# A change to a kernel

A Trainium2 kernel in Tile. Each change is traced through the code before it is run; then its result is given, and at the end why.

## The inputs

From the reference program:

~~~python
D_MODEL = 1024
BATCH = 1
SEQ = 1024
DEPTH = 1
DEC_BATCH = 1
DEC_SEQ = 32
PAST_LEN = 256
CHUNK = 64
N_BRANCH = 4
W_BR = D_MODEL
W_A = W_BR
W_B = W_BR
W_C = W_BR
H_D = 8
DK = D_MODEL // H_D
DV = W_BR // H_D
W_QK = H_D * DK
W_D = H_D * DV
K_A = 3
K_B = 4
H_B = 8
BW_B = W_B // H_B
K_C = 31
K_D = 4
LRU_C = 8.0
ALPHA = (2 * DEPTH) ** 0.25
BETA_INIT = (8 * DEPTH) ** -0.25
LN_EPS = 1e-5
RMS_EPS = 1e-6
L2_EPS = 1e-6
OFF_A = 0
OFF_B = OFF_A + 4 * W_A
OFF_C = OFF_B + 2 * W_B
OFF_D = OFF_C + 3 * W_C
OFF_DZ = OFF_D + 2 * W_QK + W_D
OFF_DA = OFF_DZ + W_D
OFF_DB = OFF_DA + H_D
OFF_G = OFF_DB + H_D
N_IN = OFF_G + N_BRANCH * D_MODEL
kernel_name = 'hybrid_streaming_encoder_step'
f32 = jnp.float32
_first_inputs = setup_inputs
_narrow_inputs = setup_inputs
~~~

The reference program's inputs, by name, type and shape:

~~~text
x_prompt: float32 [1, 1024, 1024]
x_sample: float32 [1, 32, 1024]
state_conv_a: float32 [1, 1, 2, 1024]
state_conv_b: float32 [1, 1, 3, 1024]
state_lru: float32 [1, 1, 1024]
state_conv_c: float32 [1, 1, 30, 1024]
state_conv_d: float32 [1, 1, 3, 3072]
state_delta: float32 [1, 1, 8, 128, 128]
ln_in_g: float32 [1024]
ln_in_b: float32 [1024]
w_in: float32 [1, 1024, 17424]
b_gate: float32 [1, 4, 1024]
a_conv_w: float32 [1, 3, 1024]
b_conv_w: float32 [1, 4, 1024]
b_conv_b: float32 [1, 1024]
b_wx: float32 [1, 8, 128, 128]
b_bx: float32 [1, 8, 128]
b_wa: float32 [1, 8, 128, 128]
b_ba: float32 [1, 8, 128]
b_lambda: float32 [1, 1024]
c_conv_w: float32 [1, 31, 1024]
c_conv_b: float32 [1, 1024]
c_ln_g: float32 [1, 1024]
c_ln_b: float32 [1, 1024]
d_conv_w: float32 [1, 4, 3072]
d_a_log: float32 [1, 8]
d_dt_bias: float32 [1, 8]
d_norm_g: float32 [1, 128]
w_branch: float32 [1, 4, 1024, 1024]
w_out: float32 [1, 1024, 1024]
ln_g: float32 [1, 1024]
ln_b: float32 [1, 1024]
~~~

## The kernel

This version passes the check below. Parts that the changes do not touch are left out, as marked.

~~~python
from contextlib import ExitStack
import numpy as np
import concourse.bass as bass
import concourse.tile as tile
from concourse import mybir
from concourse._compat import with_exitstack
F32 = mybir.dt.float32
F32R = mybir.dt.float32r
AF = mybir.ActivationFunctionType
OP = mybir.AluOpType
PSUM = bass.MemoryType.PSUM
DRAM = bass.MemoryType.DRAM
D = 1024
KT = 8
TP = 1024
TS = 32
T = TP + TS
NCH = 3
# ... lines 19 to 31 left out
M_A, M_B, M_C, M_D, M_DZ, M_G, M_AB = 0, 32, 48, 72, 96, 104, 136
NM = 137
_COLS = [("ln_in_g", 8, 1), ("ln_in_b", 8, 1), ("a_w", 8, 3), ("b_w", 8, 4), ("b_b", 8, 1), ("bx", 8, 1),
         ("ba", 8, 1), ("lam", 8, 1), ("c_w", 8, 31), ("c_b", 8, 1), ("c_g", 8, 1), ("c_bb", 8, 1),
         ("d_w", 24, 4), ("d_g", 1, 1), ("bg", 32, 1), ("lru", 8, 1), ("h_a", 8, 2), ("h_b", 8, 3), ("h_d", 24, 3)]
COL = {}
NCOL = 0
for _n, _t, _k in _COLS:
    COL[_n] = (NCOL, _k)
    NCOL += _t * _k
@with_exitstack
def encoder_step(ctx: ExitStack, tc: tile.TileContext, I, O):
# ... lines 44 to 57 stand in the diff
    def bcast(src, n, m):
        return bass.AP(tensor=src.tensor, offset=src.offset, ap=[[0, 128], [m, n], [1, m]])
    def col(name, t, i=0):
        c0, k = COL[name]
        j = c0 + t * k + i
        return cols[:, j:j + 1]
    def colr(name, t):
        c0, k = COL[name]
        return cols[:, c0 + t * k:c0 + (t + 1) * k]
    st_a = const.tile([128, 2, 8, 2], F32)
    st_b = const.tile([128, 2, 8, 3], F32)
    st_d = const.tile([128, 2, 24, 3], F32)
    st_c = const.tile([128, 9, 8, 6], F32)
    st_l = const.tile([128, 2, 8], F32)
    xh = xpool.tile([128, KT, T], F32R)
    xl = xpool.tile([128, KT, T], F32R)
    d_x = dram.tile([9, 128, D], F32)
    d_gc = dram.tile([72, 128], F32)
    d_ab = dram.tile([128, 4096], F32)
    d_x2 = dram.tile([64, 4096], F32)
    d_yt = dram.tile([128, 4096], F32)
# ... lines 79 to 96 stand in the diff
    early_chunks = [(0, 256), (256, 256), (512, 256), (768, 288)]
    queues = {}
    PARTS = 3
    class Queue:
        def __init__(self, rate, phase):
            self.rate, self.phase, self.acc, self.items = rate / PARTS, phase, phase, []
        def step(self):
            if not self.items:
                self.acc = self.phase
                return
            self.acc += self.rate
            while self.acc >= 0.999 and self.items:
                self.acc -= 1.0
                if next(self.items[0], self) is self:
                    self.items.pop(0)
        def drain(self):
            while self.items:
                for _ in self.items.pop(0):
                    pass
    def queue(name, rate, phase=0.0):
        queues[name] = Queue(rate, phase)
        return queues[name]
    def bg():
        for q in queues.values():
            q.step()
    def wsplit(src, p=None):
        p = p or wpool
        raw = wpool.tile([128, KT, 128], F32, name="wr")
        sp.dma_start(raw, src)
        hi = p.tile([128, KT, 128], F32R, name="wh", bufs=2 if p is wpool else 3)
        act.copy(hi, raw)
        lo = p.tile([128, KT, 128], F32R, name="wl", bufs=2 if p is wpool else 3)
        dve.tensor_sub(lo, raw, hi.bitcast(F32))
        return hi, lo
    def wsplit_ab(src, p=None):
        raw = wpool.tile([128, KT, 128], F32, name="wr")
        sp.dma_start(raw, src)
        hi = wpool.tile([128, KT, 128], F32R, name="wh")
# ... lines 135 to 137 left out
    class Job:
        def __init__(self, src, evict, done=None, rhs=None, split=wsplit, before=None, kouter=False):
            self.src, self.evict, self.done, self.rhs, self.split = src, evict, done, rhs or XR, split
            self.before, self.kouter, self.w, self.bg = before, kouter, None, False
        def load(self, p=None):
            if self.w is None:
                self.w = self.split(self.src, p)
        def products(self):
            hi, lo = self.w
            if lo is None:
# ... lines 148 to 154 stand in the diff
                if n % KT == KT - 1 and n < len(todo) - 1 and self.bg:
                    bg()
            self.evict(c, ps[:, :c[1]])
# ... lines 158 to 164 stand in the diff
                    pe.matmul(ps[:, :c[1]], lhsT=w[:, k, :], rhs=r(k)[:, cs(c)], start=(n == 0), stop=(n == len(todo) - 1))
            for ps, c in zip(pss, chunks):
                self.evict(c, ps[:, :c[1]])
    XR = (lambda k: xh[:, k, :], lambda k: xl[:, k, :])
    def run(jobs, after=None):
        for i, j in enumerate(jobs):
            j.load()
            nxt = jobs[i + 1] if i + 1 < len(jobs) else after
            if nxt is not None:
                nxt.load()
            if j.before:
                j.before()
            if j.kouter:
                j.all_chunks()
            else:
                j.bg = True
                for c in chunks:
                    j.chunk(c)
            if j.done:
                j.done()
    def layer_stats(small, xt, r):
        st = small.tile([128, 2, 6], F32, name="bnst")
        for i in range(2):
            dve.bn_stats(st[r, i], xt[r, i * 512:(i + 1) * 512])
        mv = small.tile([128, 2], F32, name="mv")
        dve.bn_aggr(mv[r], st[r])
        rs = small.tile([128, 1], F32, name="rs")
# ... lines 192 to 200 left out
    def pieces(c):
        return ((0, c[1], 0),) if sum(c) < T else ((0, c[1] - TS, 0), (c[1] - TS, TS, 1))
    def pad_tile(K1, hist, p, name):
        t = p.tile([128, 1116 if K1 == 30 else 1062], F32, name=name, bufs=2)
        pool.memset(t[:, 0:K1], 0.0)
        if K1 == 30:
            sp.dma_start(t[:, K1 + 1024:2 * K1 + 1024], hist)
        else:
            pool.tensor_copy(t[:, K1 + 1024:2 * K1 + 1024], hist)
        return t
    def pad_at(t, K1, c, o, n, late):
        a = c[0] + o + K1 * (1 + late)
        return t[:, a:a + n]
    def new_state(dst, i, t, K1):
        pool.tensor_copy(dst[:, 0, i, :], t[:, 1024:1024 + K1])
        pool.tensor_copy(dst[:, 1, i, :], t[:, 1056 + K1:1056 + 2 * K1])
    def conv(pad, K, name, ci, out, bias, acc):
        K1 = K - 1
        W = 1056 + K1
        acc = acc[:, 0:W]
        act.activation(acc, pad[:, 0:W], AF.Identity, scale=col(name, ci, 0), bias=bias)
        for i in range(1, K1):
            yield
            dve.scalar_tensor_tensor(acc, pad[:, i:i + W], col(name, ci, i), acc, op0=OP.mult, op1=OP.add)
        yield
        for a, o, n in ((0, 0, 1024), (K1 + 1024, 1024, 32)):
            dve.scalar_tensor_tensor(out[:, o:o + n], pad[:, a + K1:a + K1 + n], col(name, ci, K1), acc[:, a:a + n], op0=OP.mult, op1=OP.add)
    def short(pad, K, name, ci, out, then):
# ... lines 229 to 236 stand in the diff
    p1 = p1c.enter_context(tc.tile_pool(name="p1", bufs=2))
    sm = p1c.enter_context(tc.tile_pool(name="sm", bufs=1))
    tri = sm.tile([128, 2, 128], F32)
    upper, ones = tri[:, 0], tri[:, 1]
    def softplus(out, x, shape):
        t, s, z = (sm.tile(shape, F32, name=n) for n in ("sp_t", "sp_s", "sp_z"))
        act.activation(t, x, AF.Abs)
        act.activation(t, t, AF.Exp, scale=-1.0)
        dve.tensor_scalar(s, t, 2.0, None, op0=OP.add)
# ... lines 246 to 255 left out
    def ab_job():
        def evict(c, ps):
            if c[0] == 0:
                abT[0] = ev()
            act.copy(abT[0][:32, cs(c)], ps[0:32])
# ... lines 261 to 265 left out
    def decays():
# ... lines 267 to 270 left out
        ps = aux([128, 9, 32])
        for t in range(9):
            L, ts = tok(t)
# ... lines 274 to 285 left out
        ps = aux([128, 2, 9, 8])
# ... lines 287 to 298 left out
        ps = aux([128, 2, 128])
# ... lines 300 to 306 left out
    def qkv_job(j, h, early=False):
        i = j * 8 + h
        s = {}
        def evict(c, ps):
            if c[0] == 0:
                s["p"] = pad_tile(3, colr("h_d", i), wk if early else p1, "padc" if early else "pad")
            for o, n, late in pieces(c):
                act.copy(pad_at(s["p"], 3, c, o, n, late), ps[:, o:o + n])
        def done():
            new_state(st_d, i, s["p"], 3)
            o = ev()
            def then():
                qkv_t[j, h] = o
                if j == 2:
                    for i in (1, 0, 2):
                        act.activation(qkv_t[i, h], qkv_t[i, h], AF.Silu)
                    qa.items.append(gdn_a(h))
            qt.items.append(short(s["p"], 4, "d_w", i, o, then))
# ... lines 325 to 327 left out
    def gt(name, bufs=1):
        return POOL[-1].tile([128, 4, 128], F32, name=name, bufs=bufs)
    POOL = []
    stage = ExitStack()
    def next_stage(name):
        stage.close()
        POOL.append(stage.enter_context(tc.tile_pool(name=name, bufs=1)))
# ... lines 335 to 337 left out
        for _ in range(3 if h == 0 else 0):
# ... lines 339 to 346 left out
        def put(name, t, c0, n, L, p=128):
# ... lines 348 to 351 left out
        for c0, n, L in groups:
# ... lines 353 to 373 left out
        for c0, n, L in groups:
# ... lines 375 to 427 left out
        P = a.shape[0]
# ... lines 429 to 442 left out
        a = POOL[-1].tile([128, 64, 64], F32, name="ba")
        x = POOL[-1].tile([128, 64, 64], F32, name="bx")
# ... lines 445 to 457 left out
        qu.rate = 0.3 / PARTS
# ... lines 459 to 462 left out
        tmp = POOL[-1].tile([128, 256], F32, name="st")[:8]
# ... lines 464 to 470 left out
    XY = []
# ... lines 472 to 476 left out
    def load_g(name, hg, c, bufs, p=128, L=128):
# ... lines 478 to 480 left out
    def inverses(hg):
        for c in range(8):
            while len(inv_t) >= 2:
                yield
            X, Y = next_xy()
            lo, up = slice(0, 64), slice(64, 128)
            src = d_yt.rearrange("(k h c) (i j) -> c k i h j", k=2, h=8, c=8, i=64)
# ... lines 488 to 490 left out
            A = POOL[-1].tile([128, 4, 64], F32, name="l_a")
# ... lines 492 to 497 left out
            Q = POOL[-1].tile([128, 4, 64], F32, name="Q")
# ... lines 499 to 506 left out
    def inverses_s():
        for hg in range(2):
            while len(inv_t) >= 2:
                yield
            _, Y = next_xy()
            src = d_yts.rearrange("h (i j) -> i h j", h=8, i=32)
# ... lines 513 to 515 left out
    def states(hg, chunks):
# ... lines 517 to 519 left out
        for c in chunks:
            L, ts = tok(c)
# ... lines 522 to 526 left out
            hs = slice(hg * 4, hg * 4 + 4)
# ... lines 528 to 540 left out
            Y = inv_t[hg, c]
# ... lines 542 to 571 left out
            dve.scalar_tensor_tensor(f[:L, 1], f[:L, 0], 1.0 / 128, eq[:L, c, hs], op0=OP.mult, op1=OP.add)
            act.activation(f[:L, 1], f[:L, 1], AF.Sqrt)
            dve.reciprocal(f[:L, 2], f[:L, 1])
            dve.tensor_mul(o[:L], o[:L], bc(f[:L, 2]))
            for _ in range(3):
                yield
            ps = aux()
            for h in range(4):
# ... lines 580 to 588 stand in the diff
                s["s"] = ev()
# ... lines 590 to 595 stand in the diff
        def done():
# ... lines 597 to 611 stand in the diff
            ps = aux()
            for j in range(n):
                pe.transpose(ps[:L, j, :], out[:, tok(t0 + j)[1]], ident)
# ... lines 615 to 630 stand in the diff
        dve.tensor_mul(w, w, mv[:, :, 1])
        dve.tensor_scalar(w, w, -0.5, 1.5, op0=OP.mult, op1=OP.add)
        dve.tensor_mul(mr[:, 1], rs, w)
        yield
        yield
        ps = aux([128, 128])
        pe.transpose(ps[:18], mr.rearrange("p a b -> p (a b)"), ident)
# ... lines 638 to 671 stand in the diff
                s["x"] = ev()
# ... lines 673 to 704 stand in the diff
        def load_x(t):
            X0[t] = p0.tile([128, D], F32, name="xt", bufs=4)
            sp.dma_start(X0[t][:tok(t)[0]], I["x_prompt"][tok(t)[1], :] if t < 8 else I["x_sample"])
        def norm_x(t):
            L, ts = tok(t)
            if t + 2 < 9:
                load_x(t + 2)
            xt = X0[t]
            mu, rs = layer_stats(p0, xt, slice(0, L))
            dve.tensor_scalar(xt[:L], xt[:L], mu, rs, op0=OP.subtract, op1=OP.mult)
        def turn_x(t):
            L, ts = tok(t)
            xt = X0[t]
            for hf in range(2):
# ... lines 719 to 730 left out
                if hf:
                    dve.tensor_copy(xh[:, ks, ts], z[:, :, :L])
                else:
                    act.copy(xh[:, ks, ts], z[:, :, :L])
                (dve if t < 2 and hf else pool).tensor_tensor(xl[:, ks, ts], z[:, :, :L], xh[:, ks, ts].bitcast(F32), op=OP.subtract)
            if t < 2:
                for _ in range(4):
                    pe.matmul(warm[:, 0:128], lhsT=xt[:, 0:128], rhs=ident, start=True, stop=True)
            sp.dma_start(d_x[t, :L], xt[:L])
        load_x(0)
# ... lines 741 to 747 stand in the diff
            turn_x(t)
            first[t].load()
        sp.dma_start(rows, bcast(I["rows"], 2, 8))
        sp.dma_start(tri, I["tri"][:, 1:3])
        ahead = {(0, 0): 2, (0, 2): 3, (1, 0): 4, (1, 2): 5, (2, 0): 6, (2, 2): 7, (2, 3): 8}
        for n, c in enumerate(early_chunks):
            for i, j in enumerate(first):
                j.load(p0)
# ... lines 756 to 761 left out
        for j in first:
            j.done()
            if j is first[1]:
                qt.drain()
        qt.rate = 3 / PARTS
    gp = p1c.enter_context(tc.tile_pool(name="gp", bufs=1))
    for b in range(2):
        XY.append((gp.tile([128, 4, 64], F32, name=f"x{b}"), gp.tile([128, 4, 128], F32, name=f"y{b}")))
        pool.memset(XY[b][1], 0.0)
    p1c.enter_context(stage)
    next_stage("ga")
    jobs = []
    for h in range(1, 8):
        jobs += [qkv_job(j, h) for j in (1, 0, 2) if (j, h) != (1, 1)]
    def slower():
# ... lines 777 to 805 stand in the diff
    nsp = const.tile([128, 2, 8], F32)
    nlam = sm.tile([128, 8], F32)
    c0 = COL["lam"][0]
    dve.tensor_scalar(nlam, cols[:, c0:c0 + 8], -1.0, None, op0=OP.mult)
# ... lines 810 to 887 stand in the diff
            if prev:
                dve.tensor_add(G[d][:, cs(c)], G[d][:, cs(c)], s["m"][:, cs(c)])
# ... lines 890 to 958 stand in the diff
        src = I[n][i:i + 1]
        sp.dma_start(t, bass.AP(tensor=src.tensor, offset=src.offset, ap=[[0, 128], [1, D]]))
# ... lines 961 to 977 stand in the diff
        parts = [slice(0, 512), slice(512, D)] if t == 7 else [slice(0, D)]
        for p in parts:
            dve.scalar_tensor_tensor(y[r, p], y[r, p], mu, go[r, p], op0=OP.subtract, op1=OP.mult)
        for p in parts:
            dve.scalar_tensor_tensor(y[r, p], y[r, p], rs, bo[r, p], op0=OP.mult, op1=OP.add)
            sp.dma_start(out[:, p], y[r, p])
def _tiles(w):
    n = w.shape[1] // 128
# ... lines 986 to 989 left out
def kernel(**inputs):
# ... lines 991 to 995 left out
    w_in = np.concatenate([
        _tiles(w[:, :OFF_DA]), _tiles(w[:, OFF_G:]),
        _tiles(np.concatenate([w[:, OFF_DA:OFF_G], np.zeros((D, 112), f)], axis=1))])
    src = {
# ... lines 1000 to 1013 left out
        "w_branch": np.concatenate([_tiles(a["w_branch"][0, n]) for n in range(4)]),
# ... lines 1015 to 1022 left out
    I = {k: nc.dram_tensor(f"in_{k}", v.shape, F32, kind="ExternalInput").ap() for k, v in arrays.items()}
# ... lines 1024 to 1028 left out
    def state(x, n, k):
        return np.ascontiguousarray(x.reshape(128, n, k).transpose(2, 1, 0).reshape(1, 1, k, n * 128))
    res = [g["y_prompt"][None], g["y_sample"][None]]
# ... lines 1032 to 1036 left out
~~~

## The check

Each version is built for the chip and then run in the instruction-level simulator with its race detector on. The run must end, and the outputs must be finite and agree with the reference within bounds. A version can fail by a data race, a semaphore race, a deadlock, NaN or inf, wrong values, a read of memory that it has not written, or a refusal by the build. The simulator fills memory that was never written with NaN and refuses most reads of bytes that still belong to an earlier tile. Tile gives a tile its slot at its first write; tiles of one tag take their slots in the order in which the code first writes them, while other ready work may be reordered; a deadlock over slots is found when the kernel is built.

## Change 1, to the kernel above

~~~diff
--- before.py
+++ after.py
@@ -44,14 +44,23 @@
     nc = tc.nc
     act, dve, pool, pe, sp = nc.scalar, nc.vector, nc.gpsimd, nc.tensor, nc.sync
     const = ctx.enter_context(tc.tile_pool(name="const", bufs=1))
-    xpool = ctx.enter_context(tc.tile_pool(name="xp", bufs=1))
+    wk = ctx.enter_context(tc.tile_pool(name="wk", bufs=2))
     wpool = ctx.enter_context(tc.tile_pool(name="wp", bufs=2))
-    wk = ctx.enter_context(tc.tile_pool(name="wk", bufs=2))
-    mmp = ctx.enter_context(tc.tile_pool(name="mm", bufs=5, space=PSUM))
-    auxp = ctx.enter_context(tc.tile_pool(name="aux", bufs=3, space=PSUM))
+    evp = ctx.enter_context(tc.tile_pool(name="evp", bufs=6, side="right"))
+    xstack = ctx.enter_context(ExitStack())
+    xpool = xstack.enter_context(tc.tile_pool(name="xp", bufs=1))
+    banks = ctx.enter_context(ExitStack())
+    PS = {}
+    def psum(mm, aux_):
+        banks.close()
+        PS["mm"] = banks.enter_context(tc.tile_pool(name="mm", bufs=mm, space=PSUM))
+        PS["aux"] = banks.enter_context(tc.tile_pool(name="aux", bufs=aux_, space=PSUM))
+    psum(5, 3)
+    def mmt():
+        return PS["mm"].tile([128, 512], F32, name="mm")
     dram = ctx.enter_context(tc.tile_pool(name="scratch", bufs=1, space=DRAM))
     def aux(shape=(128, 4, 128)):
-        return auxp.tile(list(shape), F32, name="aux")
+        return PS["aux"].tile(list(shape), F32, name="aux")
     cols = const.tile([128, NCOL], F32)
     ident = const.tile([128, 128], F32)
     rows = const.tile([128, 2, 8], F32)
@@ -79,18 +88,18 @@
     d_abs = dram.tile([8, 1024], F32)
     d_yts = dram.tile([8, 1024], F32)
     d_a = dram.tile([18, 64, 4, 64], F32)
-    d_zc = dram.tile([8, 128, T], F32)
+    d_t = [dram.tile([8, 128, T], F32, name=f"d_t{n}") for n in range(4)]
+    d_z = [dram.tile([8, 128, T], F32, name=f"d_z{n}") for n in range(4)]
+    d_gate = dram.tile([32, 128, T], F32)
+    d_cp = dram.tile([8, 128, 1116], F32)
+    d_bx = dram.tile([8, 128, T], F32)
     d_g = {n: dram.tile([18, 128, 4, 128], F32, name=f"d_{n}") for n in ("k", "qd", "ke", "r", "pt")}
-    d_o = dram.tile([8, 128, T], F32)
-    d_c = dram.tile([8, 128, T], F32)
     d_mr = dram.tile([18, 128], F32)
-    d_cn = dram.tile([8, 128, T], F32)
-    d_y = dram.tile([8, 128, T], F32)
     d_mix = dram.tile([8, 128, T], F32)
     def tok(t):
         return (128 if t < 8 else TS), slice(t * 128, t * 128 + (128 if t < 8 else TS))
     def ev():
-        return wk.tile([128, T], F32, name="ev", bufs=6)
+        return evp.tile([128, T], F32, name="ev")
     def cs(c):
         return slice(c[0], c[0] + c[1])
     chunks = [(i * CW, CW) for i in range(NCH)]
@@ -148,7 +157,7 @@
                 return ((hi, 0), (hi, 1))
             return ((hi, 0), (hi, 1), (lo, 0))
         def chunk(self, c):
-            ps = mmp.tile([128, 512], F32, name="mm")
+            ps = mmt()
             todo = [(w, self.rhs[r], k) for w, r in self.products() for k in range(KT)]
             for n, (w, r, k) in enumerate(todo):
                 pe.matmul(ps[:, :c[1]], lhsT=w[:, k, :], rhs=r(k)[:, cs(c)], start=(n == 0), stop=(n == len(todo) - 1))
@@ -158,7 +167,7 @@
             if self.bg:
                 bg()
         def all_chunks(self):
-            pss = [mmp.tile([128, 512], F32, name="mm") for _ in range(NCH)]
+            pss = [mmt() for _ in range(NCH)]
             todo = [(w, self.rhs[r], k) for k in range(KT) for w, r in self.products()]
             for n, (w, r, k) in enumerate(todo):
                 for ps, c in zip(pss, chunks):
@@ -229,8 +238,8 @@
         acc = p1.tile([128, 1062], F32, name="acc", bufs=1)
         yield from conv(pad, K, name, ci, out, 0.0, acc)
         then()
-    def short_conv(pad, K, name, ci, out, bias=0.0, p=None, accn="acc"):
-        acc = (p or p1).tile([128, 1062], F32, name=accn, bufs=2 if p else 1)
+    def short_conv(pad, K, name, ci, out, bias=0.0, p=None, accn="accc"):
+        acc = (p or wk).tile([128, 1062], F32, name=accn, bufs=1)
         for _ in conv(pad, K, name, ci, out, bias, acc):
             pass
     p1c = ctx.enter_context(ExitStack())
@@ -580,9 +589,8 @@
                 pe.transpose(ps[:, h, :L], o[:L, h, :], ident[:L, :L])
             oT = gt("oT")
             act.activation(oT[:, :, :L], ps[:, :, :L], AF.Copy, scale=col("d_g", 0))
-            sp.dma_start(d_o[hs, :, ts].rearrange("h p n -> p h n"), oT[:, :, :L])
-    cglu = {}
-    def c_jobs(i):
+            sp.dma_start(d_t[3][hs, :, ts].rearrange("h p n -> p h n"), oT[:, :, :L])
+    def c_jobs(i, later=False):
         s = {}
         def sig(c, ps):
             if c[0] == 0:
@@ -590,6 +598,9 @@
             act.activation(s["s"][:, cs(c)], ps, AF.Sigmoid)
         def glu(c, ps):
             if c[0] == 0:
+                while len(qc.items) > 1:
+                    if next(qc.items[0], qc) is qc:
+                        qc.items.pop(0)
                 s["p"] = pad_tile(30, I["hist_c"][i], wk, "padc")
             for o, n, late in pieces(c):
                 dve.tensor_mul(pad_at(s["p"], 30, c, o, n, late), ps[:, o:o + n], s["s"][:, c[0] + o:c[0] + o + n])
@@ -597,15 +608,24 @@
             p = s["p"]
             sp.dma_start(O["p_conv_c"][i], p[:, 1024:1054])
             sp.dma_start(O["s_conv_c"][i], p[:, 1086:1116])
-            qc.items.append(c_conv(i, p))
+            if later:
+                sp.dma_start(d_cp[i], p)
+            else:
+                qc.items.append(c_conv(i, p))
         return [Job(I["w_in"][M_C + 8 + i], sig), Job(I["w_in"][M_C + i], glu, done)]
-    def c_conv(i, pad):
-        acc = wk.tile([128, 1086], F32, name="accc", bufs=2)
+    def c_conv(i, pad=None):
+        if pad is None:
+            pad = wk.tile([128, 1116], F32, name="padc", bufs=2)
+            sp.dma_start(pad, d_cp[i])
+            yield
+            yield
+            yield
+        acc = wk.tile([128, 1086], F32, name="accc", bufs=1)
         out = ev()
         yield from conv(pad, 31, "c_w", i, out, col("c_b", i), acc)
         yield
         yield
-        sp.dma_start(d_c[i], out)
+        sp.dma_start(d_t[2][i], out)
         for t0, n in ((0, 4), (4, 4), (8, 1)):
             yield
             L = tok(t0)[0]
@@ -615,16 +635,16 @@
             for j in range(n):
                 dve.bn_stats(st_c[:L, t0 + j, i], ps[:L, j, :])
     def stats_c():
-        mv = wk.tile([128, 9, 2], F32, name="mvc")
+        mv = wk.tile([128, 9, 2], F32, name="mvc", bufs=1)
         pool.memset(mv, 0.0)
         for t in range(9):
             L = tok(t)[0]
             dve.bn_aggr(mv[:L, t], st_c[:L, t])
         yield
         dve.tensor_scalar(mv[:, :, 1], mv[:, :, 1], LN_EPS, None, op0=OP.add)
-        rs, w = (wk.tile([128, 9], F32, name=n) for n in ("rsc", "nwc"))
+        rs, w = (wk.tile([128, 9], F32, name=n, bufs=1) for n in ("rsc", "nwc"))
         act.activation(rs, mv[:, :, 1], AF.Sqrt)
-        mr = wk.tile([128, 2, 9], F32, name="mrc")
+        mr = wk.tile([128, 2, 9], F32, name="mrc", bufs=1)
         dve.tensor_copy(mr[:, 0], mv[:, :, 0])
         dve.reciprocal(rs, rs)
         dve.tensor_mul(w, rs, rs)
@@ -638,34 +658,7 @@
         row = ev()[:18, 0:128]
         act.copy(row, ps[:18])
         sp.dma_start(d_mr, row)
-    def norm_c():
-        mu, rs = (wk.tile([128, T], F32, name="padc", bufs=2) for _ in range(2))
-        for i, t in enumerate((mu, rs)):
-            src = d_mr[9 * i:9 * i + 1, 0:1]
-            sp.dma_start(t, bass.AP(tensor=src.tensor, offset=src.offset, ap=[[0, 128], [1, T]]))
-        for k in range(8):
-            x, z = ev(), ev()
-            sp.dma_start(x, d_c[k])
-            sp.dma_start(z, d_zc[k])
-            yield
-            yield
-            dve.tensor_sub(x, x, mu)
-            yield
-            dve.tensor_mul(x, x, rs)
-            act.activation(x, x, AF.Silu, scale=col("c_g", k), bias=col("c_bb", k))
-            yield
-            dve.tensor_mul(x, x, z)
-            sp.dma_start(d_cn[k], x)
-    def zc_jobs(i):
-        s = {}
-        def zz(c, ps):
-            if c[0] == 0:
-                s["z"] = ev()
-            act.activation(s["z"][:, cs(c)], ps, AF.Silu)
-        def done():
-            sp.dma_start(d_zc[i], s["z"])
-        return [Job(I["w_in"][M_C + 16 + i], zz, done)]
-    def a_jobs(i):
+    def a_jobs(i, late=False):
         s = {}
         def xa(c, ps):
             if c[0] == 0:
@@ -673,32 +666,29 @@
             act.copy(s["x"][:, cs(c)], ps)
         def cx(c, ps):
             if c[0] == 0:
-                s["p"] = pad_tile(2, colr("h_a", i), p1, "pad")
-            for o, n, late in pieces(c):
-                dve.tensor_mul(pad_at(s["p"], 2, c, o, n, late), ps[:, o:o + n], s["x"][:, c[0] + o:c[0] + o + n])
+                s["p"] = pad_tile(2, colr("h_a", i), wk if late else p1, "padc" if late else "pad")
+            for o, n, lt in pieces(c):
+                dve.tensor_mul(pad_at(s["p"], 2, c, o, n, lt), ps[:, o:o + n], s["x"][:, c[0] + o:c[0] + o + n])
         def cx_done():
             new_state(st_a, i, s["p"], 2)
             s["y"] = ev()
-            qt.items.append(short(s["p"], 3, "a_w", i, s["y"], lambda: None))
-        def zz(c, ps):
-            if c[0] == 0:
-                s["z"] = ev()
-            act.activation(s["z"][:, cs(c)], ps, AF.Silu)
-        def zz_done():
-            dve.tensor_mul(s["y"], s["y"], s["z"])
+            if late:
+                short_conv(s["p"], 3, "a_w", i, s["y"])
+            else:
+                qt.items.append(short(s["p"], 3, "a_w", i, s["y"], lambda: None))
         def xs(c, ps):
             dve.tensor_mul(s["y"][:, cs(c)], ps, s["y"][:, cs(c)])
         def xs_done():
-            sp.dma_start(d_y[i], s["y"])
-        return [Job(I["w_in"][M_A + 16 + i], xa), Job(I["w_in"][M_A + 8 + i], cx, cx_done),
-                Job(I["w_in"][M_A + 24 + i], zz, zz_done), Job(I["w_in"][M_A + i], xs, xs_done)]
-    qi = queue("inv", 1.0)
-    qs = queue("state", 1.0, 0.67)
+            sp.dma_start(d_t[0][i], s["y"])
+        return [Job(I["w_in"][M_A + 16 + i], xa), Job(I["w_in"][M_A + 8 + i], cx, cx_done), Job(I["w_in"][M_A + i], xs, xs_done)]
+    qi = queue("inv", 1.2)
+    qs = queue("state", 1.2, 0.67)
     qa = queue("gdn_a", 3)
-    qu = queue("base", 1.4)
+    qu = queue("base", 1.7)
     qt = queue("short", 2)
     qc = queue("conv", 1.45)
-    ORDER = "Z0 Z1 Z2 Z3 Z4 Z5 Z6 Z7 A0 A1 A2 C0 A3 C1 A4 C2 A5 C3 A6 C4 A7 C5"
+    ORDER = "A0 A1 C0 A2 C1 A3 C2 A4 C3 A5 C4 C5 C6 C7"
+    N_CONV = 4
     first = [ab_job(), qkv_job(1, 0), qkv_job(0, 0), qkv_job(2, 0, True), qkv_job(1, 1, True)]
     with tc.tile_pool(name="p0", bufs=2) as p0:
         X0 = {}
@@ -741,7 +731,7 @@
         load_x(1)
         sp.dma_start(ident, I["tri"][:, 0])
         sp.dma_start(cols, I["cols"])
-        warm = mmp.tile([128, 512], F32, name="mm")
+        warm = mmt()
         norm_x(0)
         norm_x(1)
         for t in range(2):
@@ -777,29 +767,10 @@
         qt.rate = 2 / PARTS
     jobs[4].before = slower
     for n in ORDER.split():
-        jobs += {"A": a_jobs, "C": c_jobs, "Z": zc_jobs}[n[0]](int(n[1]))
-    def gated(m, i, src):
-        s = {}
-        def before():
-            s["x"] = ev()
-            sp.dma_start(s["x"], src[i])
-        def evict(c, ps):
-            if c[0] == 0:
-                s["z"] = ev()
-            act.activation(s["z"][:, cs(c)], ps, AF.Silu)
-        def done():
-            dve.tensor_mul(s["z"], s["z"], s["x"])
-            put_y(i, s["z"])
-        return Job(I["w_in"][m + i], evict, done, before=before)
-    Y_H, Y_L = [None] * 8, [None] * 8
-    def put_y(i, y):
-        Y_H[i] = yp.tile([128, T], F32R, name=f"yh{i}")
-        Y_L[i] = yp.tile([128, T], F32R, name=f"yl{i}")
-        act.copy(Y_H[i], y)
-        dve.tensor_sub(Y_L[i], y, Y_H[i].bitcast(F32))
-    YR = (lambda k: Y_H[k], lambda k: Y_L[k])
-    zd = [gated(M_DZ, i, d_o) for i in range(8)]
-    run(jobs, zd[0])
+        i = int(n[1])
+        jobs += a_jobs(i) if n[0] == "A" else c_jobs(i, i >= N_CONV)
+    last = a_jobs(6, True) + a_jobs(7, True)
+    run(jobs, last[0])
     for q in (qa, qu, qi, qs):
         while q.items:
             bg()
@@ -810,78 +781,258 @@
     softplus(nsp[:, 0], nlam, [128, 8])
     dve.tensor_scalar(nsp[:, 1], nsp[:, 0], -8.0, None, op0=OP.mult)
     dve.tensor_scalar(nsp[:, 0], nsp[:, 0], -4.0, None, op0=OP.mult)
+    qt.drain()
+    qc.drain()
     p1c.close()
-    def b_jobs(i):
-        s = {}
-        def xb(c, ps):
-            if c[0] == 0:
-                s["p"] = pad_tile(3, colr("h_b", i), wk, "padc")
-            for o, n, late in pieces(c):
-                act.copy(pad_at(s["p"], 3, c, o, n, late), ps[:, o:o + n])
-        def xb_done():
-            new_state(st_b, i, s["p"], 3)
-            xc = s["xc"] = ev()
-            short_conv(s["p"], 4, "b_w", i, xc, col("b_b", i), wk, "accc")
-            s["h"], s["l"] = (wk.tile([128, T], F32R, name="ev", bufs=6) for _ in range(2))
-            act.copy(s["h"], xc)
-            dve.tensor_sub(s["l"], xc, s["h"].bitcast(F32))
-            wr = gwp.tile([128, 2, 128], F32, name="gwr")
-            wh = gwp.tile([128, 2, 128], F32R, name="gwh")
-            wl = gwp.tile([128, 2, 128], F32R, name="gwl")
-            sp.dma_start(wr[:, 0], I["b_wx"][i])
-            sp.dma_start(wr[:, 1], I["b_wa"][i])
-            act.copy(wh, wr)
-            dve.tensor_sub(wl, wr, wh.bitcast(F32))
-            s["w"] = wh, wl
-        def zz(c, ps):
-            if c[0] == 0:
-                s["z"] = ev()
-            act.activation(s["z"][:, cs(c)], ps, AF.Silu)
-        def gates():
-            wh, wl = s["w"]
-            g = s["g"] = wk.tile([128, T], F32, name="padc", bufs=2)
-            gx = s["gx"] = wk.tile([128, T], F32, name="accc", bufs=2)
-            for c in chunks:
-                for t, j, b in ((g, 1, "ba"), (gx, 0, "bx")):
-                    ps = mmp.tile([128, 512], F32, name="mm")
-                    for n, (w, r) in enumerate(((wh, "h"), (wh, "l"), (wl, "h"))):
-                        pe.matmul(ps[:, :c[1]], lhsT=w[:, j, :], rhs=s[r][:, cs(c)], start=(n == 0), stop=(n == 2))
-                    act.activation(t[:, cs(c)], ps[:, :c[1]], AF.Sigmoid, bias=col(b, i))
-                if c is not chunks[-1]:
-                    yield
-            xc = s["xc"]
-            dve.tensor_mul(xc, xc, gx)
-            e = gx
-            act.activation(e, g, AF.Exp, scale=nsp[:, 1, i:i + 1])
-            act.activation(g, g, AF.Tanh, scale=nsp[:, 0, i:i + 1])
-            dve.scalar_tensor_tensor(g, e, 1.0, g, op0=OP.add, op1=OP.mult)
-            a = e
-            dve.tensor_scalar(a, g, 1.0, None, op0=OP.add)
-            dve.scalar_tensor_tensor(g, a, 1.0, g, op0=OP.add, op1=OP.mult)
-            act.activation(g, g, AF.Sqrt, scale=-1.0)
-            dve.tensor_mul(xc, xc, g)
-            h = g
-            dve.tensor_tensor_scan(h[:, 0:TP], a[:, 0:TP], xc[:, 0:TP], 0.0, op0=OP.mult, op1=OP.add)
-            dve.tensor_tensor_scan(h[:, TP:T], a[:, TP:T], xc[:, TP:T], col("lru", i), op0=OP.mult, op1=OP.add)
-            pool.tensor_copy(st_l[:, 0, i:i + 1], h[:, TP - 1:TP])
-            pool.tensor_copy(st_l[:, 1, i:i + 1], h[:, T - 1:T])
-            dve.tensor_mul(h, h, s["z"])
-            put_y(i, h)
-        return [Job(I["w_in"][M_B + i], xb, xb_done), Job(I["w_in"][M_B + 8 + i], zz, lambda: qb.items.append(gates()))]
-    gwp = ctx.enter_context(tc.tile_pool(name="gwp", bufs=1))
-    yp = ctx.enter_context(tc.tile_pool(name="yp", bufs=1))
+    HT = T // 2
+    HC = HT // 2
+    w2c = xstack.enter_context(ExitStack())
+    w2 = w2c.enter_context(tc.tile_pool(name="w2", bufs=1))
+    TH = {j: w2.tile([128, 4, HT], F32R, name=f"th{j}") for j in (1, 2, 4)}
+    TL = {j: w2.tile([128, 4, HT], F32R, name=f"tl{j}") for j in (1, 2, 4)}
+    lo_t, up_t = slice(0, HT), slice(HT, T)
+    def build_t():
+        f = lambda a: a.bitcast(F32)
+        late = []
+        for k in range(4):
+            h11, h12, h21, h22 = (f(xh[:, j, t]) for j, t in ((k, lo_t), (k, up_t), (4 + k, lo_t), (4 + k, up_t)))
+            l11, l12, l21, l22 = (f(xl[:, j, t]) for j, t in ((k, lo_t), (k, up_t), (4 + k, lo_t), (4 + k, up_t)))
+            def split(t, th, tl):
+                act.copy(th, t)
+                dve.tensor_sub(tl, t, f(th))
+            e = ev()
+            t, u = e[:, lo_t], e[:, up_t]
+            dve.tensor_sub(t, h12, h11)
+            dve.tensor_sub(u, l12, l11)
+            yield
+            dve.tensor_add(t, t, u)
+            split(t, TH[1][:, k], TL[1][:, k])
+            yield
+            dve.tensor_sub(u, h22, t)
+            dve.tensor_add(u, u, l22)
+            yield
+            split(u, TH[2][:, k], TL[2][:, k])
+            dve.tensor_sub(t, h21, u)
+            yield
+            dve.tensor_add(t, t, l21)
+            split(t, TH[4][:, k], TL[4][:, k])
+            yield
+            if k % 2 == 0:
+                late.append(ev())
+            e3 = late[-1][:, lo_t if k % 2 == 0 else up_t]
+            dve.tensor_sub(e3, h22, h12)
+            dve.tensor_sub(u, l22, l12)
+            yield
+            dve.tensor_add(e3, e3, u)
+            yield
+        T3.extend((late[k // 2][:, lo_t if k % 2 == 0 else up_t], xh[:, k, up_t], xl[:, k, up_t]) for k in range(4))
+    T3 = []
+    XS = {"11": lambda p, k: (xh, xl)[p][:, k, lo_t], "21": lambda p, k: (xh, xl)[p][:, 4 + k, lo_t],
+          "22": lambda p, k: (xh, xl)[p][:, 4 + k, up_t], "t3": lambda p, k: (xh, xl)[p][:, k, up_t],
+          "t1": lambda p, k: (TH, TL)[p][1][:, k], "t2": lambda p, k: (TH, TL)[p][2][:, k],
+          "t4": lambda p, k: (TH, TL)[p][4][:, k]}
+    class Pair:
+        def __init__(self, sp_, sq_, func, bias, out):
+            self.src, self.func, self.bias, self.out, self.ops = (sp_, sq_), func, bias, out, {}
+        def load(self):
+            self.raw = [wpool.tile([128, KT, 128], F32, name="wr") for _ in range(2)]
+            for t, s in zip(self.raw, self.src):
+                sp.dma_start(t, s)
+        def prep(self):
+            P, Q = self.raw
+            a11, a12, a21, a22 = P[:, 0:4], P[:, 4:8], Q[:, 0:4], Q[:, 4:8]
+            def split(name, src, p, tag):
+                t = p.tile([128, KT, 128], F32R, name=tag)
+                act.copy(t[:, 0:4], src)
+                dve.tensor_sub(t[:, 4:8], src, t[:, 0:4].bitcast(F32))
+                self.ops[name] = t
+            s = w2.tile([128, 4, 128], F32, name="s")
+            dve.tensor_add(s, a21, a22)
+            split("11", a11, wpool, "wh")
+            yield
+            split("t1", s, wpool, "wh")
+            dve.tensor_sub(s, s, a11)
+            yield
+            split("t2", s, wpool, "wl")
+            split("21", a12, wpool, "wl")
+            yield
+            dve.tensor_sub(a12, a12, s)
+            dve.tensor_sub(a21, a11, a21)
+            split("t3", a21, w2, "o3")
+            yield
+            split("t4", a22, w2, "o4")
+            yield
+            split("22", a12, w2, "o2")
+        def run(self, step):
+            res = [ev(), ev()]
+            ps, mu = {}, {}
+            def product(j, name, bank, start, then, stop=False):
+                if start:
+                    ps[bank] = [mmt(), mmt()]
+                w = self.ops[name]
+                for c in range(2):
+                    b = ps[bank][c][:, :HC]
+                    sl = slice(c * HC, (c + 1) * HC)
+                    n = 0
+                    for k in range(4):
+                        for wo, p in ((0, 0), (0, 1), (4, 0)):
+                            pe.matmul(b, lhsT=w[:, wo + k, :], rhs=XS[name](p, k)[:, sl], start=(start and n == 0), stop=(stop and n == 11), skip_group_check=True)
+                            n += 1
+                    then(c, b)
+                    if c == 0:
+                        bg()
+                step(j)
+                bg()
+            def keep(name):
+                def then(c, b):
+                    if c == 0:
+                        mu[name] = w2.tile([128, HT], F32, name="mu", bufs=2)
+                    act.copy(mu[name][:, c * HC:(c + 1) * HC], b)
+                return then
+            def plus(i, half, name):
+                def then(c, b):
+                    a = half * HT + c * HC
+                    dve.tensor_add(res[i][:, a:a + HC], b, mu[name][:, c * HC:(c + 1) * HC])
+                    if c == 1:
+                        half_done(i, half)
+                return then
+            def half_done(i, half):
+                t = res[i][:, half * HT:(half + 1) * HT]
+                if self.func is not None:
+                    act.activation(t, t, self.func, bias=self.bias[i])
+                self.out(i, half, t)
+            def m7(c, b):
+                keep("u2")(c, b)
+                plus(1, 1, "u2")(c, ps["c"][c][:, :HC])
+            def m4(c, b):
+                act.activation(res[1][:, c * HC:(c + 1) * HC], b, self.func or AF.Copy, bias=self.bias[1] if self.func else 0.0)
+                if c == 1:
+                    self.out(1, 0, res[1][:, lo_t])
+            product(1, "11", "a", True, keep("m1"))
+            product(2, "t1", "c", True, lambda c, b: None)
+            product(3, "t2", "a", False, keep("u1"))
+            product(4, "21", "b", True, plus(0, 0, "m1"), True)
+            product(5, "t3", "a", False, m7)
+            product(6, "t4", "a", False, m4, True)
+            product(7, "22", "c", False, plus(0, 1, "u1"), True)
+    def run_pairs(pairs, after):
+        pairs[0].load()
+        for _ in pairs[0].prep():
+            pass
+        split3 = T3.pop
+        for n, p in enumerate(pairs):
+            nxt = pairs[n + 1] if n + 1 < len(pairs) else None
+            nx = pairs[n + 2] if n + 2 < len(pairs) else None
+            if n == 0:
+                if nxt:
+                    nxt.load()
+                for t, th, tl in T3:
+                    act.copy(th, t)
+                    dve.tensor_sub(tl, t, th.bitcast(F32))
+            st = {"now": p.rest if n else None, "nxt": nxt.prep() if nxt else None}
+            def step(j):
+                if j == 1:
+                    if st["now"] is not None:
+                        for _ in st["now"]:
+                            pass
+                    if n and nxt:
+                        nxt.load()
+                elif j >= 3 and nxt:
+                    next(st["nxt"], None)
+                elif j >= 6 and after is not None and nxt is None:
+                    after.load()
+            p.run(step)
+            if nxt:
+                nxt.rest = st["nxt"]
+    def b_mix(i):
+        pad = pad_tile(3, colr("h_b", i), wk, "padc")
+        sp.dma_start(pad[:, 3:1027], d_bx[i][:, 0:TP])
+        sp.dma_start(pad[:, 1030:1062], d_bx[i][:, TP:T])
+        wr = wk.tile([128, 2, 128], F32, name="gwr", bufs=1)
+        wh = wk.tile([128, 2, 128], F32R, name="gwh", bufs=1)
+        wl = wk.tile([128, 2, 128], F32R, name="gwl", bufs=1)
+        sp.dma_start(wr[:, 0], I["b_wx"][i])
+        sp.dma_start(wr[:, 1], I["b_wa"][i])
+        for _ in range(4):
+            yield
+        new_state(st_b, i, pad, 3)
+        xc = ev()
+        acc = wk.tile([128, 1062], F32, name="accc", bufs=1)
+        yield from conv(pad, 4, "b_w", i, xc, col("b_b", i), acc)
+        act.copy(wh, wr)
+        dve.tensor_sub(wl, wr, wh.bitcast(F32))
+        yield
+        xhi, xlo = (evp.tile([128, T], F32R, name="ev") for _ in range(2))
+        act.copy(xhi, xc)
+        dve.tensor_sub(xlo, xc, xhi.bitcast(F32))
+        yield
+        g = wk.tile([128, T], F32, name="padc", bufs=2)
+        gx = wk.tile([128, T], F32, name="accc", bufs=1)
+        for c in chunks:
+            for t, j, b in ((g, 1, "ba"), (gx, 0, "bx")):
+                ps = PS["aux"].tile([128, 512], F32, name="aux")
+                for n, (w, r) in enumerate(((wh, xhi), (wh, xlo), (wl, xhi))):
+                    pe.matmul(ps[:, :c[1]], lhsT=w[:, j, :], rhs=r[:, cs(c)], start=(n == 0), stop=(n == 2))
+                act.activation(t[:, cs(c)], ps[:, :c[1]], AF.Sigmoid, bias=col(b, i))
+            yield
+        dve.tensor_mul(xc, xc, gx)
+        e = gx
+        act.activation(e, g, AF.Exp, scale=nsp[:, 1, i:i + 1])
+        act.activation(g, g, AF.Tanh, scale=nsp[:, 0, i:i + 1])
+        yield
+        dve.scalar_tensor_tensor(g, e, 1.0, g, op0=OP.add, op1=OP.mult)
+        yield
+        a = e
+        dve.tensor_scalar(a, g, 1.0, None, op0=OP.add)
+        dve.scalar_tensor_tensor(g, a, 1.0, g, op0=OP.add, op1=OP.mult)
+        act.activation(g, g, AF.Sqrt, scale=-1.0)
+        yield
+        yield
+        dve.tensor_mul(xc, xc, g)
+        yield
+        h = g
+        dve.tensor_tensor_scan(h[:, 0:TP], a[:, 0:TP], xc[:, 0:TP], 0.0, op0=OP.mult, op1=OP.add)
+        yield
+        dve.tensor_tensor_scan(h[:, TP:T], a[:, TP:T], xc[:, TP:T], col("lru", i), op0=OP.mult, op1=OP.add)
+        pool.tensor_copy(st_l[:, 0, i:i + 1], h[:, TP - 1:TP])
+        pool.tensor_copy(st_l[:, 1, i:i + 1], h[:, T - 1:T])
+        sp.dma_start(d_t[1][i], h)
+    qx = queue("x", 3)
+    qx.items.append(build_t())
+    run(last)
+    qx.drain()
+    psum(6, 2)
+    def pair_of(src, dst, func=None, bias=None, then=None):
+        def out(i, half, t):
+            sp.dma_start(dst[i][:, half * HT:(half + 1) * HT], t)
+            if then and half == 1 and i == 0:
+                then()
+        return Pair(I["w_in"][src], I["w_in"][src + 1], func, bias or [0.0, 0.0], out)
+    def started(i):
+        def then():
+            qm.items.append(b_mix(i))
+            qm.items.append(b_mix(i + 1))
+        return then
+    qm = queue("mix", 0.52 * PARTS)
+    for i in range(N_CONV, 8):
+        qm.items.append(c_conv(i))
+    qm.items.append(stats_c())
+    pairs = [pair_of(M_B + i, d_bx[i:i + 2], then=started(i)) for i in range(0, 8, 2)]
+    for n, m in ((0, M_A + 24), (1, M_B + 8), (2, M_C + 16), (3, M_DZ)):
+        pairs += [pair_of(m + i, d_z[n][i:i + 2], AF.Silu) for i in range(0, 8, 2)]
+    for n in (0, 3, 2, 1):
+        pairs += [pair_of(M_G + n * 8 + d, d_gate[n * 8 + d:n * 8 + d + 2], AF.Sigmoid, [col("bg", n * 8 + d), col("bg", n * 8 + d + 1)])
+                  for d in range(0, 8, 2)]
+    Y_H, Y_L = [None] * 8, [None] * 8
+    YR = (lambda k: Y_H[k], lambda k: Y_L[k])
     G = {}
-    def gate_job(n, d, last):
-        def evict(c, ps):
-            if c[0] == 0:
-                G[d] = ev() if not last or d < 6 else wk.tile([128, T], F32, name="padc", bufs=2)
-            act.activation(G[d][:, cs(c)], ps, AF.Sigmoid, bias=col("bg", n * 8 + d))
-        return Job(I["w_in"][M_G + n * 8 + d], evict)
     def wb_job(n, d, prev, last):
         s = {}
         def before():
+            G[d] = ev() if not last or d < 6 else (g2.tile([128, T], F32, name="g2") if d == 6 else wk.tile([128, T], F32, name="accc", bufs=1))
+            sp.dma_start(G[d], d_gate[n * 8 + d])
             if prev:
-                s["m"] = wk.tile([128, T], F32, name="accc", bufs=2)
+                s["m"] = wk.tile([128, T], F32, name="padc", bufs=2)
                 sp.dma_start(s["m"], d_mix[d])
         def evict(c, ps):
             dve.tensor_mul(G[d][:, cs(c)], ps, G[d][:, cs(c)])
@@ -890,69 +1041,73 @@
         def done():
             if not last:
                 sp.dma_start(d_mix[d], G[d])
-        return Job(I["w_branch"][n * 8 + d], evict, done, rhs=YR, before=before, kouter=last and d == 7)
-    def branch_jobs(n, prev, spread=True, last=False):
-        g = [gate_job(n, d, not spread) for d in range(8)]
-        w = [wb_job(n, d, prev, last) for d in range(8)]
-        if not spread:
-            return g, w
-        r = g[0:2]
-        for d in range(8):
-            r += [w[d]] + g[d + 2:d + 3]
-        return r
-    qb = queue("b", 1)
-    qn = queue("norm", 1.5)
-    jd = branch_jobs(3, False)
-    jb = [j for i in range(8) for j in b_jobs(i)]
-    jbb = branch_jobs(1, True)
-    gc_, wc_ = branch_jobs(2, True, spread=False)
-    ga_, wa_ = branch_jobs(0, True, spread=False, last=True)
-    c67 = c_jobs(6) + c_jobs(7)
-    run(zd, c67[0])
-    run(c67, jd[0])
-    run(jd, jb[0])
-    qc.drain()
-    qn.items.append(stats_c())
-    run(jb, jbb[0])
-    run(jbb[:1], jbb[1])
-    qb.drain()
-    qn.items.append(norm_c())
-    run(jbb[1:], gc_[0])
-    qn.drain()
-    for k in range(8):
-        y = wk.tile([128, T], F32, name="accc", bufs=2)
-        sp.dma_start(y, d_cn[k])
-        put_y(k, y)
-    run(gc_, wc_[0])
-    run(wc_, ga_[0])
-    for k in range(8):
-        y = wk.tile([128, T], F32, name="accc", bufs=2)
-        sp.dma_start(y, d_y[k])
-        put_y(k, y)
-    run(ga_, wa_[0])
-    woh = xpool.tile([128, KT, T], F32R, name="xh")
-    wol = xpool.tile([128, KT, T], F32R, name="xl")
+        return Job(I["w_branch"][n * 8 + d], evict, done, rhs=YR, before=before, kouter=d in (0, 7))
+    branches = (0, 3, 2, 1)
+    wb = {n: [wb_job(n, d, n != branches[0], n == branches[-1]) for d in range(8)] for n in branches}
+    run_pairs(pairs, wb[branches[0]][0])
+    xstack.close()
+    yp = ctx.enter_context(tc.tile_pool(name="yp", bufs=1))
+    g2 = yp
+    def put_y(i, y):
+        Y_H[i] = yp.tile([128, T], F32R, name=f"yh{i}")
+        Y_L[i] = yp.tile([128, T], F32R, name=f"yl{i}")
+        act.copy(Y_H[i], y)
+        dve.tensor_sub(Y_L[i], y, Y_H[i].bitcast(F32))
+    def st(dtype=F32, n=T):
+        return yp.tile([128, n], dtype, name="st", tag="st", bufs=16)
+    staged = []
+    def stage_y(n):
+        if n == 2:
+            mu, rs = st(), st()
+            for i, t in enumerate((mu, rs)):
+                src = d_mr[9 * i:9 * i + 1, 0:1]
+                sp.dma_start(t, bass.AP(tensor=src.tensor, offset=src.offset, ap=[[0, 128], [1, T]]))
+        for k in range(8):
+            t, z = st(), ev() if n == 2 else st()
+            sp.dma_start(t, d_t[n][k])
+            sp.dma_start(z, d_z[n][k])
+            yield
+            yield
+            if n == 2:
+                dve.tensor_sub(t, t, mu)
+                yield
+                dve.tensor_mul(t, t, rs)
+                act.activation(t, t, AF.Silu, scale=col("c_g", k), bias=col("c_bb", k))
+                yield
+            dve.tensor_mul(t, t, z)
+            staged.append(t)
+    woh, wol = [], []
     def w_out():
         for k in range(KT):
-            w = wk.tile([128, T], F32, name="accc", bufs=2)
+            w = wk.tile([128, T], F32, name="padc", bufs=2)
             sp.dma_start(w[:, :D], I["w_out"][k * 128:(k + 1) * 128, :])
-            act.copy(woh[:, k, :D], w[:, :D])
-            dve.tensor_sub(wol[:, k, :D], w[:, :D], woh[:, k, :D].bitcast(F32))
-            yield
-    qn.items.append(w_out())
-    run(wa_[:7], wa_[7])
+            yield
+            woh.append(st(F32R, D))
+            wol.append(st(F32R, D))
+            act.copy(woh[k], w[:, :D])
+            dve.tensor_sub(wol[k], w[:, :D], woh[k].bitcast(F32))
+            yield
+    qn = queue("norm", 1.5)
+    for _ in stage_y(branches[0]):
+        pass
+    for b, n in enumerate(branches):
+        for k in range(8):
+            put_y(k, staged.pop(0))
+        nxt = branches[b + 1] if b + 1 < 4 else None
+        if nxt == 1:
+            qm.drain()
+        qn.items.append(w_out() if nxt is None else stage_y(nxt))
+        run(wb[n][:7], wb[n][7])
+        if nxt is not None:
+            qn.drain()
+        run(wb[n][7:], wb[nxt][0] if nxt is not None else None)
     qn.drain()
-    run(wa_[7:])
     for k in range(8):
         put_y(k, G[k])
     for nm, t in (("conv_a", st_a), ("conv_b", st_b), ("conv_d", st_d)):
         for s, p in ((0, "p_"), (1, "s_")):
             sp.dma_start(O[p + nm], t[:, s].rearrange("p a b -> p (a b)"))
     sp.dma_start(O["lru"], st_l)
-    def wide(src):
-        t = wpool.tile([128, D], F32, name="wr")
-        sp.dma_start(t, bass.AP(tensor=src.tensor, offset=src.offset, ap=[[0, 128], [1, D]]))
-        return t
     gi, bi = (wpool.tile([128, D], F32, name="wh") for _ in range(2))
     go, bo = (wpool.tile([128, D], F32, name="wl") for _ in range(2))
     for t, n, i in ((gi, "ln_in", 0), (bi, "ln_in", 1), (go, "ln_out", 0), (bo, "ln_out", 1)):
@@ -961,17 +1116,17 @@
     for t in (8, 0, 1, 2, 3, 4, 5, 6, 7):
         r = slice(0, 128) if t < 8 else slice(96, 128)
         ts = slice(t * 128, t * 128 + 128) if t < 8 else slice(928, 1056)
-        xr = wk.tile([128, T], F32, name="accc", bufs=2)[r, :D]
+        xr = wk.tile([128, T], F32, name="padc", bufs=2)[r, :D]
         sp.dma_start(xr, d_x[t, :r.stop - r.start])
         pool.tensor_tensor(xr, xr, gi[r], op=OP.mult)
         pool.tensor_tensor(xr, xr, bi[r], op=OP.add)
         y = ev()
         for c in range(2):
-            ps = mmp.tile([128, 512], F32, name="mm")
+            ps = mmt()
             hs = slice(c * 512, (c + 1) * 512)
             todo = [(a, w, k) for k in range(KT) for a, w in ((Y_H, woh), (Y_L, woh), (Y_H, wol))]
             for n, (a, w, k) in enumerate(todo):
-                pe.matmul(ps, lhsT=a[k][:, ts], rhs=w[:, k, hs], start=(n == 0), stop=(n == len(todo) - 1))
+                pe.matmul(ps, lhsT=a[k][:, ts], rhs=w[k][:, hs], start=(n == 0), stop=(n == len(todo) - 1))
             dve.scalar_tensor_tensor(y[r, hs], xr[:, hs], ALPHA, ps[r], op0=OP.mult, op1=OP.add)
         mu, rs = layer_stats(wk, y, r)
         out = O["y_prompt"][ts, :] if t < 8 else O["y_sample"]
~~~

### Trace

1. Hunks in order.
- Pools: `wk`, `wp`, a new `evp` (bufs=6, `side="right"`), `xp` inside `xstack`; PSUM pools behind `psum()`, 5+3 banks and later 6+2.
- DRAM: `d_t`, `d_z`, `d_gate`, `d_cp`, `d_bx` replace five tensors; `ev` moves to `evp`.
- `chunk`, `all_chunks`, `warm` use `mmt()`.
- `short_conv` uses `accc` in `wk`, bufs=1.
- `states` writes `d_t[3]`; `c_jobs` gains `later` and a `qc` drain loop; `c_conv` reloads `padc` from `d_cp`.
- `stats_c` tiles get bufs=1; `norm_c` and `zc_jobs` go.
- `a_jobs` loses the z job and gains `late`; queue rates, ORDER and N_CONV=4 change.
- New: `build_t`, `Pair`, `run_pairs`, `b_mix`, pool `w2` (TH, TL, s, o2, o3, o4, mu).
- `wb_job` loads gates from `d_gate`; new `stage_y`, `st` (bufs=16), `w_out` as lists; the tail uses `padc`.

2. Algebra. With a11=P lo, a12=P hi, a21=Q lo, a22=Q hi and B11=h11, B12=h12, B21=h21, B22=h22, this is Winograd's form. S1=a21+a22, S2=S1-a11, S4=a12-S2, S3=a11-a21. T1=B12-B11, T2=B22-T1, T3=B22-B12, and the code's t4=B21-T2. Bank a holds P1, then U2=P1+S2·T2, U3=U2+S3·T3, then U3+a22·t4=C21. Bank b gives P2, and P2+m1=C11. Bank c holds P5; U3+P5=C22 in `m7`; P5+S4·B22+u1=C12. All four outputs are right, and each split reads `s`, `a12`, `a21` before the in-place update in program order. `xh[:, k, up_t]` is overwritten with T3 after `run(last)`; "11", "21" and "22" read other regions. The sums close.

3. PSUM. Three keys × 2 tiles = 6 `mm` banks, and `psum(6, 2)` gives 6+2=8. HC=264 fp32 fits in 512. Each group starts with `start and n == 0` in its own bank. The Trainium skill, "PSUM — Partial Sum Buffer", says a synchronised read of a partial sum inside an accumulation group is allowed. `all_chunks` needs 3 banks. Every DVE op has one PSUM input. No bank fault follows.

4. Weight slots in `prep`. `wh` has 2 slots: "11" and "t1" of the next pair are written after product 3, when products 1 and 2 have released the old ones. "t2" and "21" follow product 4, o3 product 5, o4 product 6 and o2 product 7, each after the last reader of the slot it takes. `wr`: `nxt.load()` comes at j==1, after `rest`. `after.load()` sits in `elif j >= 6 ... nxt is None` and is reached on the last pair. `mu` with 2 slots: u2 is first written in product 5, and m1's last reader is in product 4. These orders hold.

5. `accc` at one slot. In phase 1 only `c_conv` in `qc` uses it, one item at a time. `qc.drain()` precedes `run(last)`, where `short_conv` uses it. In `qm`, items run in turn, and `gx` is written after `conv` has finished with `acc`. G[7] in the last branch follows `qm.drain()`. Uses are sequential.

6. `padc` in phase 1, 2 slots. At `glu` of C1, the items are at most [conv0], and pad1 takes the second slot. At C2 the loop drains until one item is left, so conv0 is emitted before pad2. At C4, pad3 is pending and pad4 takes the other slot; pad4 is released by its DMAs. C5 to C7 then share that slot while conv3 runs. The loop `while len(qc.items) > 1` closes this.

7. `ev`, 6 slots. `build_t` allocates e0, late0, e1, e2, late1, e3. At rate 1 per `bg()` and 9 `bg()` per job, its 28 yields end near job 4 of `last`. Live at worst: x or y, e, and two late tiles, so at most 5. The late tiles stay until the T3 split at n==0, before pair 0 writes `res`. During pairs: `res` 2 plus `b_mix` 3 (xc, xhi, xlo) = 5. In the branch with `stage_y(2)`: G[d], the previous G and z, about 3. In the last branch G[0..5] hold all 6, G[6] is `g2` and G[7] is `accc`; `w_out` uses none. `put_y(k, G[k])` frees them. The count stays within 6.

8. DRAM order: does `b_mix(i+1)` read `d_bx[i+1]` before it is written? `then` fires at half 1 of i=0, in product 7. Output 1 was written in products 5 and 6. Both are complete in program order.

9. Timing of `qm`. Rate 0.52 per `bg()`, 14 `bg()` per pair, 36 pairs: about 262 steps. `c_conv`: 3+30+2+3 yields plus the end = 39, ×4 = 156. `stats_c` takes 4, so it ends near step 160, pair 22. `b_mix` takes about 20 each, ×8 = 160, so some remain after the pairs. `d_mr` and `d_t[2]` are written before `stage_y(2)`; `qm.drain()` precedes `stage_y(1)`. Leftover `b_mix` shares `padc` with `s["m"]`. About 55 steps remain; branch 0 has no `m` and gives 9 `bg()` for each of jobs 1 to 6, 28 steps. The rest run in branch 3, where `b_mix` may hold `pad` and `g`.

10. Can `m` and `b_mix` cycle over `padc`? `pad`'s last reader is in `conv`, before `g` is written, so `b_mix` has at most one `padc` tile with readers still to be emitted. `m[d]` has pending readers only in job d. That makes two live tiles in 2 slots, and a new tile waits only on readers already emitted. No cycle arises, since slots come from a free pool.

11. `st`, 16 slots. `stage_y(0)`: 16 tiles, z freed after its multiply. The staged tiles are read by `put_y` before the next stage is emitted. `put_y` waits for the previous branch's matmuls, all emitted earlier. `stage_y(2)`: 2+8=10. `w_out`: 16 after the staged tiles are released. This fits exactly.

12. SBUF in the pair phase, per partition. `xp` 67584; `evp` 25344; `wpool` 3×2×4096=24576; `w2`: TH/TL 6×8448=50688, s 2048, o2–o4 12288, mu 4224, total 69248; `wk`: padc 8928, accc 4344, gate weights 3072, small tiles under 1 KiB. `const`: about 2.3 KiB cols, st_c 1728, ident 512, the rest under 1.5 KiB. The sum is about 210.0 KB against about 212,992 bytes: 67584+25344+24576+69248=186752; +16344=203096; +about 7000=210,100. It fits by about 3 KiB, with the small tiles of `layer_stats` left out. The last phase has `yp` 33×4224=139392 and is smaller. Phase 1 drops one `accc` slot.

13. Operands. `act.activation(..., AF.Copy, bias=0.0)` uses an immediate; Silu bias 0.0 likewise. `skip_group_check=True` covers the reopened groups. F32R tiles are written by `act.copy` and `tensor_sub` as before. A removed wait: A jobs no longer have `zz_done` between `short` and `xs`. `xs` evicts after 2 `bg()` calls; `short` needs 3 nexts at the rate in force.

14. Count for K=3. `conv` yields once in the loop (i=1), once after, then writes `out`: next 1 does the activation, next 2 the tap, next 3 the write of `s["y"]`. `slower` sets `qt.rate = 2 / PARTS`. `chunk` calls `bg()` at n=7 and n=15 before `self.evict`. The empty queue has `acc` reset to 0 (the qkv items are long finished by A1): 0.667 gives no step, 1.333 gives one. One next has run at the first evict. `dve.tensor_mul(s["y"][:, cs(c)], ps, s["y"][:, cs(c)])` for chunk 0 is thus emitted before any write of `y`. No printed line drains `qt` first: the `xs` job has no `before`. Even a carried `acc` gives at most 2 nexts.

15. Weighing. At A0, the first `xs` evict reads `s["y"]`, which nothing has written; the tile's slot holds an earlier `ev` tile's bytes. This is certain on every schedule and comes in phase 1, ahead of the tight space margin's only rival, a build refusal. The forecast is a refused read of unwritten memory.

Verdict before the run: it reads memory that it has not written, or goes out of bounds (chance of passing: 7 in 100).

### Result

The version read memory that it had not written, or went out of bounds.

~~~text
RuntimeError: Attempt to read data for sbuf tensor ev_4782 (id: 465) accessed memory that's potentially conflicting with
  - ev_3629 (line 102, id: 360)
~~~

## Trying a fix

Step 14 found it: `ev_4782` (id 465) fits A0's `s["y"]`, read in `xs` before `short` writes it. `ev_3629` (id 360), from line 102's `ev`, still owns those bytes. The repair must finish `qt` before every `xs` job; one `before` covers all A jobs.

~~~diff
--- before.py
+++ after.py
@@ -681,5 +681,5 @@
         def xs_done():
             sp.dma_start(d_t[0][i], s["y"])
-        return [Job(I["w_in"][M_A + 16 + i], xa), Job(I["w_in"][M_A + 8 + i], cx, cx_done), Job(I["w_in"][M_A + i], xs, xs_done)]
+        return [Job(I["w_in"][M_A + 16 + i], xa), Job(I["w_in"][M_A + 8 + i], cx, cx_done), Job(I["w_in"][M_A + i], xs, xs_done, before=qt.drain)]
     qi = queue("inv", 1.2)
     qs = queue("state", 1.2, 0.67)
~~~

`run` calls `before` ahead of the first `xs` chunk, so both ranges of `y` are written before any eviction reads them. `qt` exists when `a_jobs` is called, and for the late jobs it is empty. No tile or byte is added; `y` only takes its `ev` slot earlier. The remaining risk is a second fault in the pair or branch phases, which the stopped run may not have reached; their printed slot orders hold on recount. Chance of passing: 80 in 100.

The patched version passed the check.

The pass confirms that the early read was the fault, and that no second one stops the simulator; the patched version was not run on a chip. The patch cures it, and gives up spreading `short` over the first `bg()` calls of `xs`; none of it has run by then, since `cx_done` queues it after the last `bg()` of its job. "before every `xs` job" asks too much: with `late`, `short_conv` has already written `s["y"]`, so only A0 to A5 need the drain. Draining at the top of `xs` would also do.

## Why change 1 failed

The rule comes from the code: a generator on a queue emits a write only at the `next` that reaches it, which for `short` is the last one, so the reader's code must come after that `next`, however the scheduler orders the rest.

The `xs` line also stands in the passing kernel. There the `zz` job lay between, with 9 `bg()` calls, 6 steps for the 3 needed.

A chip would be harmed (from the code, not run): the third `next` falls at n=15 of the second chunk and overwrites all of `out`, so the first chunk loses its factor `ps`.

The trace in hindsight. Step 14 decided it; its count holds.

Step 2's "each split reads `s`, `a12`, `a21` before the in-place update" is false as written: "t2", "t3" and "22" read `s`, `a21` and `a12` after it, as the form needs; its algebra holds.

Step 7's "about 3" leaves out xc, xhi and xlo of the `b_mix` that step 9 places in the same branch; with them the count is 6, still within the slots.

Step 4 is false: "'t1' ... after product 3", "'t2' and '21' follow product 4, o3 product 5, o4 product 6 and o2 product 7". Only "11" follows product 3; "t1" follows 4, "t2" and "21" 5, o3 6, o4 7, o2 the next pair's product 1.

Step 9: "×8 = 160" and "About 55 steps remain"; `b_mix` takes 19, 152 in all, 50 remain.

Step 15: "ahead of ... a build refusal"; a refusal precedes any run.

Step 12's "and is smaller" is false: `yp`'s 139392 bytes take the place of `xp` and `w2`, 67584+69248=136832, so the last phase is 2560 bytes larger. Its sums also rested on left-out small tiles; the build's acceptance settles the space doubt. Its "about 2.3 KiB cols" is low as well: `NCOL` is 625, so `cols` takes 2500 bytes, about 2.4 KiB.

To carry over. When a change removes or reorders a job between the queuing of a generator and the first reader of its output tile, or lowers the queue's rate, count the `bg()` calls times the queue's rate up to that read and compare with the number of `next` calls needed to emit the write.
